# A change to a kernel

A Trainium2 kernel in raw Bass. Each change is traced through the code before it is run; then its result is given, and at the end why.

## The inputs

From the reference program:

~~~python
D_MODEL = 1024
BATCH = 1
SEQ = 256
DEPTH = 1
LRU_WIDTH = D_MODEL // 4
LRU_BLOCKS = 4
LRU_BLOCK_W = LRU_WIDTH // LRU_BLOCKS
LRU_CONV = 4
LRU_C = 8.0
GLA_HEADS = 4
GLA_DV = (D_MODEL // 4) // GLA_HEADS
GLA_DK = GLA_DV // 2
GLA_GATE_RANK = 16
GLA_TAU = 16.0
GLA_CHUNK = 64
MOBA_HEADS = 8
MOBA_DH = (D_MODEL // 2) // MOBA_HEADS
MOBA_BLOCK = 256
MOBA_TOPK = 3
MOBA_Q_CHUNK = 128
REL_BUCKETS = 32
REL_MAX_DIST = 128
D_FF = -(-8 * D_MODEL // (3 * 256)) * 256
GLA_QK_W = GLA_HEADS * GLA_DK
GLA_V_W = GLA_HEADS * GLA_DV
MOBA_W = MOBA_HEADS * MOBA_DH
D_MIX = LRU_WIDTH + GLA_V_W + MOBA_W
IN_SPLITS = (LRU_WIDTH, LRU_WIDTH, GLA_QK_W, GLA_QK_W, GLA_V_W, GLA_GATE_RANK, GLA_V_W, MOBA_W, MOBA_W, MOBA_W)
D_IN = sum(IN_SPLITS)
RMS_EPS = 1e-6
NEG_INF = -1e30
DEPTH_2 = 2
CHUNK = 64
N_A = DEPTH_2 // 2
N_B = DEPTH_2 - N_A
CONV_WIDTH = 3
N_HEADS = 16
HEAD_DIM = D_MODEL // N_HEADS
D_FF_2 = -(-8 * D_MODEL // (3 * 256)) * 256
Q_BLOCK = 128
N_MOD = 6
def setup_inputs(seed=0):
    out = dict(first_inputs(seed))
    for name, value in second_inputs(seed + 1).items():
        if name != "x":
            out[name + "_2"] = value
    return out
def setup_inputs(seed=0):
    import zlib
    import numpy as np
    out = dict(_drawn_inputs(seed))
    spreads = {}
    factors = {'post_mix_norm': 3.05,
     'pre_ffn_norm': 3.246,
     'post_ffn_norm': 4.436,
     'lru_ba': 64.0,
     'lru_bx': 44.181,
     'gla_gate_b': 8.0,
     'gla_norm': 3.808,
     'w_ada_kv_2': 3.003,
     'b_ada_kv_2': 8.0,
     'w_k_2': 4.225,
     'w_f_2': 8.0,
     'b_f_2': 6.888,
     'attn_w_q_2': 4.186}
    for name, (base, spread) in spreads.items():
        noise = np.random.default_rng([zlib.crc32(name.encode()), seed]).standard_normal(out[name].shape)
        drawn = base * np.exp(spread * noise) if base else spread * noise
        out[name] = __import__('jax').numpy.asarray(drawn.astype(out[name].dtype))
    for name, factor in factors.items():
        out[name] = (out[name] * factor).astype(out[name].dtype)
    return out
~~~

## The kernel

This version passes the check below. Parts that the changes do not touch are left out, as marked.

~~~python
import itertools
import math
import numpy as np
import concourse.bass as bass
from concourse import mybir
from concourse.alu_op_type import AluOpType as ALU
F32 = mybir.dt.float32
F32R = mybir.dt.float32r
BF16 = mybir.dt.bfloat16
ACT = mybir.ActivationFunctionType
AX = mybir.AxisListType
P = 128
S = 256
NT = S // P
D = 1024
KB = D // P
DFF = 2816
COLS = 256
TURNS = DFF // COLS
SLOT = KB * COLS
NRAW, NHL, NADA = 4, 4, 2
RMS_EPS, LN_EPS = 1e-6, 1e-5
DEEPNORM_ALPHA = 4.0 ** 0.25
# ... lines 24 to 27 left out
CHUNK = 64
# ... lines 29 to 33 left out
MIX, FFN0, CONV, FFN1, FOXKV, FOXQ, FFN2 = range(7)
# ... lines 35 to 42 left out
def half_uses():
# ... lines 44 to 47 left out
    last, half_of, free_by, side = {}, {}, {}, 0
    for use in uses:
# ... lines 50 to 57 left out
    for stage, ffn in ((CONV, 1), (FOXKV, 2)):
# ... lines 59 to 63 left out
        self.nc, self.made = nc, {}
# ... lines 65 to 85 left out
def weight_slots(t):
# ... lines 87 to 90 left out
    for name, at, more in mixer:
# ... lines 92 to 95 left out
    def ffn(n, w_gate, w_up, w_down, places):
        order = [("gate", 0), ("up", 0), ("gate", 1), ("up", 1), ("down", 0)]
        for turn in range(2, TURNS - 2):
# ... lines 99 to 101 left out
        for kind, turn in order:
            source = t_source(w_down, turn * COLS) if kind == "down" else f_source(w_gate if kind == "gate" else w_up, turn * COLS)
# ... lines 104 to 118 left out
    for name, source in fox:
# ... lines 120 to 122 left out
CHUNKS, PARTS = 14, 4
# ... lines 124 to 127 left out
    places, before, last = [], [], {}
# ... lines 129 to 133 left out
        last[place] = q
# ... lines 135 to 141 left out
class Core:
    def __init__(self, nc, t):
        self.nc, self.t, self.sig = nc, t, Signals(nc)
# ... lines 145 to 148 left out
        self.hi = sb("hi", [P, NHL, SLOT], F32R)
        self.lo = sb("lo", [P, NHL, SLOT], F32R)
        self.x_res = sb("x_res", [P, NT, D])
        self.xs_a = sb("xs_a", [P, KB, 2, S], F32R)
# ... lines 153 to 159 left out
        self.ps = nc.alloc_psum_tensor("ps", [P, 8, 512], F32)
# ... lines 161 to 165 left out
        self.norm_cols = sb("norm_cols", [P, NT, 6])
# ... lines 167 to 172 left out
        self.stats = small[:, 4:16]
        self.pairs = self.half[:, :, :, :].rearrange("p a b n -> p (a b n)").rearrange("p (a b n) -> p a b n", a=4, b=2)
        self.c_row = view(work, 0, D)
        self.scr = [view(work, 4 * D + n * D, D) for n in range(2)]
        self.row_gain = [view(work, 8 * D + n * D, D) for n in range(3)]
        self.x_of = (self.xs_a, self.xs_a, self.xs_b)
# ... lines 179 to 202 left out
        self.at = {name: n for n, (name, _, _) in enumerate(self.slots)}
        self.landings, self.before = [], []
        seen, last = [0] * NRAW, [None] * NRAW
# ... lines 206 to 218 left out
    def chunk(self, n):
        at = slice(n * KB, (n + 1) * KB)
# ... lines 221 to 223 left out
    def tokens_out(self, base):
        return [self.ps[:, base + 2 * tb:base + 2 * tb + 2, :].rearrange("p a n -> p (a n)") for tb in range(NT)]
    def modulation(self, stage, k):
        if stage == MIX:
            return self.col("pre_mix_norm", k), None
        if stage == FFN0:
            return self.col("pre_ffn_norm", k), None
        if stage == CONV:
            return self.acol(1, k), self.acol(0, k)
# ... lines 233 to 241 stand in the diff
TURN_BANK = {MIX: 4, FFN0: 0, CONV: 0, FFN1: 0, FOXKV: 0, FOXQ: 0, FFN2: 0}
# ... lines 243 to 248 stand in the diff
    sp, sig, t = c.nc.sync, c.sig, c.t
    def load(n):
        name, source, place = c.slots[n]
        if c.before[n] is not None:
            sp.wait_ge(sig("w_lo"), c.before[n] + 1)
        dst = c.raw[:, place, :].rearrange("p (k n) -> p k n", k=source.shape[1])
        if source.shape[1] * source.shape[2] < SLOT:
            dst = c.raw[:, place, :].rearrange("p (k n) -> p k n", k=KB)[:, :, 0:source.shape[2]]
        sp.dma_start(dst, source).then_inc(sig(f"w_landed{place}"), 16)
    x_view = t["x"].rearrange("a (t p) n -> p (a t) n", p=P)
    for tb in range(NT):
        sp.dma_start(c.x_res[:, tb, :], x_view[:, tb, :]).then_inc(sig(f"x_landed{tb}"), 16)
    load(0)
    sp.dma_start(c.b_f, t["b_f_2"].rearrange("(h a) -> h a", a=1)).then_inc(sig("gate_landed"), 16)
    for n in range(1, c.at["up0.0"]):
# ... lines 264 to 266 left out
    for n in range(c.at["up0.0"], c.at["up2.0"]):
# ... lines 268 to 270 left out
    for n in range(c.at["up2.0"], len(c.slots)):
        load(n)
    out = t["out"].rearrange("a (t p) n -> p (a t) n", p=P)
    for tb in range(NT):
        for side in range(2):
            part = slice(side * 512, side * 512 + 512)
            sp.wait_ge(sig("out_ok"), 2 * tb + side + 1)
            sp.dma_start(out[:, tb, part], c.x_res[:, tb, part]).then_inc(sig("out_stored"), 16)
    sp.wait_ge(sig("out_stored"), 32 * NT)
def tensor_program(c):
    pe, sig, ps, at = c.nc.tensor, c.sig, c.ps, c.at
    hi, lo, xs_a, xs_b = c.hi, c.lo, c.xs_a, c.xs_b
    def f_slot(name, bank, xs, blocks=2):
# ... lines 284 to 286 left out
        for b in range(blocks):
            out = ps[:, bank + b, :]
            for k in range(KB):
                w = slice(k * COLS + b * P, k * COLS + b * P + P)
                if k:
                    pe.matmul(out[:, 0:S], lo[:, h, w], xs[:, k, 0, :], start=False, stop=False)
                last = pe.matmul(out, hi[:, h, w], xs[:, k, :, :].rearrange("p a n -> p (a n)"), start=(k == 0), stop=(k == KB - 1))
                if not k:
                    pe.matmul(out[:, 0:S], lo[:, h, w], xs[:, k, 0, :], start=False, stop=False)
        last.then_inc(sig("w_used"), 1)
    def f_half(name, bank, xs, tb, blocks=2, stage=None):
        s = at[name]
        h, tok = s % NHL, slice(tb * P, tb * P + P)
        pe.wait_ge(sig("w_lo"), s + 1)
        for b in range(blocks):
            out = ps[:, bank + b, :].rearrange("p (a n) -> p a n", a=2)
            for k in range(KB):
                w = slice(k * COLS + b * P, k * COLS + b * P + P)
                if stage is not None and b == 0 and k % 2 == 0:
                    pe.wait_ge(sig("take_lo"), 4 * (2 * stage + tb) + k // 2 + 1)
                pe.matmul(out[:, :, tok], hi[:, h, w], xs[:, k, :, tok], start=(tb == 0 and k == 0), stop=False, skip_group_check=True)
                if tb == NT - 1:
                    last = pe.matmul(out[:, 0, :], lo[:, h, w], xs[:, k, 0, :], start=False, stop=(k == KB - 1), skip_group_check=True)
        if tb == NT - 1:
            last.then_inc(sig("w_used"), 1)
    def t_half(name, base, xs, k0, tb, first, final):
# ... lines 313 to 328 stand in the diff
    def v_slot(name, bank, xs):
        s = at[name]
        h = s % NHL
        pe.wait_ge(sig("w_lo"), s + 1)
        for tb in range(NT):
            out, tok = ps[:, bank, tb * S:tb * S + S], slice(tb * P, tb * P + P)
            for k in range(KB):
                w = slice(k * COLS, k * COLS + COLS)
# ... lines 337 to 345 stand in the diff
            tr.then_inc(sig("turned"), 1)
    def head(tile, j):
        return tile[64 * (j % 2):64 * (j % 2) + 64, j // 2, :]
    def scores_of(j, q, k, first):
        for block, n in QUERY_BLOCKS:
            tb = block // P
            last = pe.matmul(ps[:, 4 + j, block:block + n], q[:, tb * P:tb * P + P], k[:, 0:n], start=first, stop=True, skip_group_check=True)
# ... lines 353 to 359 left out
    def weigh(probs_t, values, j0, group):
        pe.wait_ge(sig("probs_t"), group + 1)
        for j in range(4):
            out = ps[64 * (j % 2):64 * (j % 2) + 64, 4, (j // 2) * S:(j // 2) * S + S]
            v = slice(64 * (j0 + j), 64 * (j0 + j) + 64)
            pe.matmul(out, values[:, 0, v], probs_t[:, j, 0:S], start=True, stop=False, skip_group_check=True)
            last = pe.matmul(out[:, P:S], values[:, 1, v], probs_t[:, j, S:S + P], start=False, stop=True, skip_group_check=True)
        last.then_inc(sig("weighed"), 1)
# ... lines 368 to 375 stand in the diff
        f_half(names[2], banks[2], xs, 1)
    def gate(n, turn_):
        pe.wait_ge(sig("gate_sum"), n * TURNS + turn_)
        f_slot(f"gate{n}.{turn_}", gate_bank(turn_), c.x_of[n])
    def up(n, turn_):
        pe.wait_ge(sig("up_sum"), n * TURNS + turn_)
        f_slot(f"up{n}.{turn_}", 6, c.x_of[n])
# ... lines 383 to 385 left out
    def down(n, turn_):
        for tb in range(NT):
            down_half(n, turn_, tb)
    def feed_forward(n):
# ... lines 390 to 396 left out
        for turn_ in (TURNS - 2, TURNS - 1):
            gate(n, turn_)
# ... lines 399 to 406 stand in the diff
    pe.wait_ge(sig("f_sum"), SUM["g_lr"])
    f_slot("mq0", 0, xs_a)
# ... lines 409 to 438 left out
        last = pe.matmul(ps[:, n // 2, (n % 2) * S:(n % 2) * S + S], c.wab[:, n, :], c.xc[:, n % 2, :], start=True, stop=True)
# ... lines 440 to 455 left out
    for tb in range(NT):
        last = pe.transpose(ps[:, 6, tb * P:(tb + 1) * P], c.klast[:, tb * P:(tb + 1) * P], c.ident[:, :])
    last.then_inc(sig("klast_turned"), 1)
    pe.wait_ge(sig("klast_t"), 1)
    for n, (bank, to) in enumerate(((6, 0), (7, 0), (6, S))):
        rows = slice(64 * (n % 2), 64 * (n % 2) + 64)
        last = pe.matmul(ps[:, bank, to:to + S], c.klast_t[rows, n // 2, :], c.gv[rows, n // 2, :], start=True, stop=True)
# ... lines 463 to 467 left out
    first = True
    for hp in range(2):
        for n in range(1, 4):
            pe.matmul(ps[:, 4, hp * S + n * CHUNK:hp * S + (n + 1) * CHUNK], c.state[:, n - 1, hp * P:(hp + 1) * P],
                      c.qd[:, n * CHUNK:(n + 1) * CHUNK], start=first, stop=False, skip_group_check=True)
            first = False
    for h in range(4):
        for pr in range(2):
            last = pe.matmul(ps[64 * (h % 2):64 * (h % 2) + 64, 4, (h // 2) * S + pr * P:(h // 2) * S + (pr + 1) * P],
                             c.gv[:, pr, 64 * h:64 * h + 64], c.attn[:, 2 * h + pr, :], start=False, stop=True, skip_group_check=True)
# ... lines 478 to 482 left out
    t_half("w_out0", 0, xs_b, 0, 0, False, False)
    pe.wait_ge(sig("split_lo"), SPLIT["gla"])
# ... lines 485 to 504 stand in the diff
        if held:
            pe.wait_ge(sig("f_sum"), SUM[names[held[-1]]])
# ... lines 507 to 512 left out
    pe.wait_ge(sig("split_lo"), SPLIT["conv2"])
    t_half("conv_out2", 0, xs_b, 4, 0, False, False)
    pe.wait_ge(sig("split_lo"), SPLIT["conv3"])
# ... lines 516 to 542 stand in the diff
    pe.wait_ge(sig("take_lo"), 4 * (2 * FOXQ + 0) + 4)
    f_slot("zf", 0, xs_a, 1)
    pe.wait_ge(sig("take_lo"), 4 * (2 * FOXQ + 1) + 4)
    f_slot("k0", FOX_BANK["k0"], xs_a)
    pe.wait_ge(sig("f_sum"), SUM["zf"])
    f_slot("q0", FOX_BANK["q0"], xs_b)
    pe.wait_ge(sig("f_sum"), SUM["k0"])
    f_slot("q1", FOX_BANK["q1"], xs_b)
    def fox_scores(g):
        for n, j in enumerate(HEAD_ORDER):
# ... lines 553 to 556 left out
            bank = ps[:, 4 + j, :]
            pe.matmul(bank[:, 0:P + S], c.pick[:, 4 * g + j:4 * g + j + 1].to_broadcast([P, P]), c.minus_f[:, :],
                      start=True, stop=False, skip_group_check=True)
            pe.matmul(bank.rearrange("p (a n) -> p a n", a=2)[:, :, 0:P], c.ident16[:, :], c.mask16[:, None, :].to_broadcast([P, 2, P]),
                      start=False, stop=False, skip_group_check=True)
# ... lines 562 to 608 left out
    t_half("fo2", 0, xs_a, 4, 0, False, False)
    pe.wait_ge(sig("split_lo"), SPLIT["fox3"])
    t_half("fo3", 0, xs_a, 6, 0, False, True)
# ... lines 612 to 621 stand in the diff
    down_half(2, TURNS - 1, 0)
    for turn_ in range(TURNS - 3, TURNS):
        down_half(2, turn_, 1)
def scalar_program(c):
    act, sig, t, ps, at, half = c.nc.scalar, c.sig, c.t, c.ps, c.at, c.half
    xs = {"a": c.xs_a, "b": c.xs_b}
    steps = [0]
    def step(instruction):
        steps[0] += 1
        instruction.then_inc(sig("act_step"), 1)
        act.wait_ge(sig("act_step"), steps[0])
    def high(n):
        name, _, place = c.slots[n]
        act.wait_ge(sig(f"w_landed{place}"), c.landings[n])
        if n >= NHL:
            act.wait_ge(sig("w_used"), n - NHL + 1)
        act.activation(c.hi[:, n % NHL, :], c.raw[:, place, :], ACT.Copy).then_inc(sig("w_hi"), 1)
    def half_free(use):
        for name, value in HALF_FREE[use]:
            act.wait_ge(sig(name), value)
# ... lines 642 to 648 stand in the diff
                if shift is None:
                    made = act.activation(c.pairs[:, p, k, :], src, ACT.Copy, scale=scale)
                else:
                    made = act.activation(c.pairs[:, p, k, :], src, ACT.Identity, scale=scale, bias=shift)
            return made
        def high_part(p):
            act.activation(dst[:, 2 * p:2 * p + 2, 0, tok], c.pairs[:, p, :, :], ACT.Copy).then_inc(sig("take_hi"), 1)
        half_free(("take", stage, tb))
        made = scaled(1)
        act.wait_ge(sig("take_tmp"), 2 * (2 * stage + tb) + 1)
        high_part(0)
        step(made)
        high_part(1)
        made = scaled(3)
        act.wait_ge(sig("take_tmp"), 2 * (2 * stage + tb) + 2)
        high_part(2)
        step(made)
        high_part(3)
    def f_low(name, bank, scale=1.0):
        half_free(("f_sum", name))
        act.wait_ge(sig("w_used"), at[name] + 1)
        act.activation(half[:, HALF_OF[name], :, :], ps[:, bank:bank + 2, S:2 * S], ACT.Copy, scale=scale).then_inc(sig("f_low"), 1)
    def f_low16(name, bank):
        half_free(("f_sum", name))
        act.wait_ge(sig("w_used"), at[name] + 1)
        act.activation(half[0:16, HALF_OF[name], 0, :], ps[0:16, bank, S:2 * S], ACT.Copy).then_inc(sig("f_low"), 1)
    def v_copy(name, bank, dst):
        act.wait_ge(sig("w_used"), at[name] + 1)
        act.activation(dst, ps[:, bank, :].rearrange("p (a n) -> p a n", a=NT), ACT.Copy).then_inc(sig("v_copied"), 1)
    def exps(probs, tile, group):
        neg, total = tile[:, 0:8], tile[:, 8:16]
        act.wait_ge(sig("neg_max"), group + 1)
        for j in range(4):
            for tb, (block, n) in enumerate(QUERY_BLOCKS):
                e = act.activation(probs[:, j, block:block + n], probs[:, j, block:block + n], ACT.Exp,
                                   bias=neg[:, tb * 4 + j:tb * 4 + j + 1], accum_out=total[:, tb * 4 + j:tb * 4 + j + 1])
# ... lines 685 to 692 left out
    def split_high(dst, k, source):
        act.activation(dst[:, k:k + 2, 0, :], source, ACT.Copy).then_inc(sig("split_hi"), 1)
    def weighed_high(dst, k, group):
        act.wait_ge(sig("weighed"), group + 1)
# ... lines 697 to 715 stand in the diff
        def gate_low(turn_):
            act.wait_ge(sig("w_used"), at[f"gate{n}.{turn_}"] + 1)
            if turn_:
                act.wait_ge(sig("gate_sum"), n * TURNS + turn_)
            bank = gate_bank(turn_)
            act.activation(half[:, 0, :, :], ps[:, bank:bank + 2, S:2 * S], ACT.Copy).then_inc(sig("gate_low"), 1)
# ... lines 722 to 724 left out
        def up_low(turn_):
            act.wait_ge(sig("w_used"), at[f"up{n}.{turn_}"] + 1)
# ... lines 727 to 794 left out
    step(act.activation(c.ee, c.ee, ACT.Exp, scale=-1.0))
# ... lines 796 to 811 left out
        last = act.activation(c.ri[:, n, :], ps[:, n // 2, (n % 2) * S:(n % 2) * S + S], ACT.Sigmoid,
                              bias=c.col("lru_ba" if n < 2 else "lru_bx", n % 2))
# ... lines 814 to 816 left out
    act.activation(c.sv[0], c.sv[0], ACT.Exp, scale=-1.0).then_inc(sig("lam_exp"), 1)
# ... lines 818 to 825 left out
    act.activation(c.e_neg, c.cum, ACT.Exp, scale=-1.0).then_inc(sig("gla_exp"), 1)
    last_cum = c.cum.rearrange("p (c n) -> p c n", n=CHUNK)[:, :, CHUNK - 1]
    for n in range(NCH):
        part = slice(n * CHUNK, (n + 1) * CHUNK)
        last = act.activation(c.e_last[:, part], c.cum[:, part], ACT.Exp, scale=-1.0, bias=c.cum[:, (n + 1) * CHUNK - 1:(n + 1) * CHUNK])
# ... lines 831 to 835 left out
    act.activation(c.klast_t, ps[:, 6, 0:S].rearrange("p (a n) -> p a n", a=NT), ACT.Copy).then_inc(sig("klast_t"), 1)
# ... lines 837 to 839 left out
        last = act.activation(c.tt[:, b, :], c.ri[:, b, :], ACT.Tanh, scale=c.sv[3][:, b:b + 1])
# ... lines 841 to 846 left out
    act.activation(c.osq, out_gla, ACT.Square).then_inc(sig("gla_sq"), 1)
# ... lines 848 to 850 left out
    act.activation(c.gelu, c.gelu, ACT.Sigmoid, scale=2.0 * math.sqrt(2.0 / math.pi)).then_inc(sig("gelu_sig"), 1)
# ... lines 852 to 859 left out
    high(at["gate0.0"])
    act.wait_ge(sig("split_lo"), SPLIT["gla"])
    rms_squares(0, 1, "w_out256")
    normed_squares(0, 1)
    high(at["up0.0"])
# ... lines 865 to 871 stand in the diff
    high(at["v0"])
    act.wait_ge(sig("mods"), 2)
    take(CONV, 0)
    rms_squares(1, 2, "down0.10")
    high(at["b0"])
    take(CONV, 1)
    high(at["c1"])
    n = at["c0"]
    for j in range(4):
        for m, kind in enumerate("cvb"):
# ... lines 882 to 887 left out
    high(at["gate1.0"])
    ln_squares(0, 0)
    high(at["up1.0"])
    act.wait_ge(sig("folded"), 1)
    take(FFN1, 0)
    high(at["gate1.1"])
# ... lines 894 to 908 left out
    act.wait_ge(sig("w_used"), at["down1.10"] + 1)
# ... lines 910 to 914 left out
    act.wait_ge(sig("w_used"), at["fv3"] + 1)
    act.activation(c.vN[:, 1, :], c.tokens_out(4)[1], ACT.Copy).then_inc(sig("fox_v_act"), 1)
    def fox_exps(g):
        neg, total = c.soft[:, 0:8], c.soft[:, 8:16]
# ... lines 919 to 936 left out
    step(act.activation(c.ef, c.ef, ACT.Exp, scale=-1.0))
# ... lines 938 to 942 left out
        last = act.activation(c.minus_f[0:16, block:block + n], c.ff[:, 0:n], ACT.Copy, scale=-1.0)
# ... lines 944 to 982 left out
def vector_program(c):
    dve, sig, ps, at, half = c.nc.vector, c.sig, c.ps, c.at, c.half
    xs = {"a": c.xs_a, "b": c.xs_b}
    steps = [0]
    muls = [0]
    def mark(instruction):
        steps[0] += 1
        instruction.then_inc(sig("dve_step"), 1)
    def settle():
        dve.wait_ge(sig("dve_step"), steps[0])
    def step(instruction):
        mark(instruction)
        settle()
    def low(n):
        h, place = n % NHL, c.slots[n][2]
        dve.wait_ge(sig("w_hi"), n + 1)
        dve.tensor_tensor(c.lo[:, h, :], c.raw[:, place, :], c.hi[:, h, :].bitcast(F32), ALU.subtract).then_inc(sig("w_lo"), 1)
    def half_free(use):
        for name, value in HALF_FREE[use]:
            dve.wait_ge(sig(name), value)
    def take(stage, tb):
        dst, tok = xs[TAKE_TO[stage]], slice(tb * P, tb * P + P)
        def scaled(p):
            for k in range(2):
                scale, shift = c.modulation(stage, 2 * p + k)
                src = c.turned_pair(stage, tb, p, k)
                if shift is None:
                    made = dve.tensor_scalar(c.pairs[:, p, k, :], src, scale, None, ALU.mult)
                else:
                    made = dve.tensor_scalar(c.pairs[:, p, k, :], src, scale, shift, ALU.mult, ALU.add)
            made.then_inc(sig("take_tmp"), 1)
        def low_part(p):
            dve.wait_ge(sig("take_hi"), 4 * (2 * stage + tb) + p + 1)
# ... lines 1016 to 1024 stand in the diff
        dve.wait_ge(sig("f_low"), SUM[name])
        dve.tensor_tensor(dst, ps[:, bank:bank + 2, 0:S], half[:, HALF_OF[name], :, :], ALU.add).then_inc(sig("f_sum"), 1)
    def f_sum16(name, bank, dst):
        dve.wait_ge(sig("f_low"), SUM[name])
        dve.tensor_tensor(dst, ps[0:16, bank, 0:S], half[0:16, HALF_OF[name], 0, :], ALU.add).then_inc(sig("f_sum"), 1)
    def ada_step(q):
        chunk, part = divmod(q, PARTS)
        place = ADA_PLACE[q]
        total, bias = c.chunk(chunk)
        dve.wait_ge(sig(f"ada_landed{place}"), 16 * ADA_PLACE[:q + 1].count(place))
        for b in range(2):
            w = c.ada_raw[:, place, b * D:(b + 1) * D]
            dve.scalar_tensor_tensor(w, w, 1.0, c.c_row, ALU.mult, ALU.mult,
                                     accum_out=total[:, 2 * part + b:2 * part + b + 1]).then_inc(sig("ada_mul"), 1)
        if part == PARTS - 1:
            dve.wait_ge(sig("ada_mul"), 2 * (q + 1))
            dve.scalar_tensor_tensor(total, total, 1.0 if chunk in SCALES else 0.0, bias, ALU.add, ALU.add).then_inc(sig("mods"), 1)
    def fold(slot, ln, layer, scale_chunk):
        g, b = (c.columns(ln + x, layer * KB, KB) for x in ("_g_2", "_b_2"))
        sc = c.ada_cols[:, scale_chunk * KB:(scale_chunk + 1) * KB]
        sh = c.ada_cols[:, (scale_chunk - 1) * KB:scale_chunk * KB]
        dve.tensor_tensor(c.folded[:, slot, 0, :], g, sc, ALU.mult)
        step(dve.tensor_tensor(c.folded[:, slot, 1, :], b, sc, ALU.mult))
# ... lines 1048 to 1076 stand in the diff
            dve.wait_ge(sig("row0_landed"), 16 * (2 + stage))
            dve.wait_ge(sig("row2_landed"), 16 * (2 + stage))
        if add:
            dve.wait_ge(sig("residual"), 4 * stage + part)
            made = dve.tensor_tensor(c.x_res[:, tb, :], c.scr[tb], c.row_gain[2], ALU.add)
        else:
            made = dve.tensor_tensor(c.scr[tb], c.scr[tb], c.row_gain[0], ALU.mult)
        made.then_inc(sig("residual"), 1)
    def logits(probs, tile, group, write, order=HEAD_ORDER):
        for j in order:
            dve.wait_ge(sig("scores"), 4 * group + PLACE[j] + 1)
            for tb, (block, n) in enumerate(QUERY_BLOCKS):
# ... lines 1089 to 1091 left out
        for tb, (block, n) in enumerate(QUERY_BLOCKS):
# ... lines 1093 to 1095 left out
    def divide(probs, tile, group):
        total = tile[:, 8:16]
        dve.wait_ge(sig("exps"), group + 1)
        step(dve.reciprocal(total, total))
# ... lines 1100 to 1104 left out
    def split_low(dst, k, source, name):
        dve.wait_ge(sig("split_hi"), SPLIT[name])
        dve.tensor_tensor(dst[:, k:k + 2, 1, :], source, dst[:, k:k + 2, 0, :].bitcast(F32), ALU.subtract).then_inc(sig("split_lo"), 1)
# ... lines 1108 to 1120 left out
    def feed_forward(n):
        stage = FFN_STAGE[n]
# ... lines 1123 to 1127 left out
        def gate_sum(turn_):
# ... lines 1129 to 1131 left out
            bank = gate_bank(turn_)
            dve.tensor_tensor(c.gg[:, 0, :, :], ps[:, bank:bank + 2, 0:S], half[:, 0, :, :], ALU.add).then_inc(sig("gate_sum"), 1)
        def up_sum(turn_):
# ... lines 1135 to 1137 left out
            dve.tensor_tensor(c.gg[:, 1, :, :], ps[:, 6:8, 0:S], half[:, 1, :, :], ALU.add).then_inc(sig("up_sum"), 1)
# ... lines 1139 to 1191 left out
    for tb in range(NT):
        dve.wait_ge(sig(f"x_landed{tb}"), 16)
        dve.scalar_tensor_tensor(c.scr[tb], c.x_res[:, tb, :], 1.0, c.x_res[:, tb, :], ALU.mult, ALU.mult,
# ... lines 1195 to 1201 stand in the diff
    take(MIX, 1)
    low(1)
    low(2)
# ... lines 1205 to 1210 left out
    dve.tensor_scalar(c.zz, ps[:, 5, 0:S], c.col("gla_gate_b"), None, ALU.add).then_inc(sig("gate_z_ok"), 1)
# ... lines 1212 to 1216 left out
    def moba_logits(g):
        def write(j, tb, out, scores):
            bias = c.moba_bias[:, 4 * g + j, :] if tb else c.moba_bias[:, 4 * g + j, P:S]
            return dve.scalar_tensor_tensor(out, scores, DH ** -0.5, bias, ALU.mult, ALU.add)
# ... lines 1221 to 1237 left out
    for n in range(NCH):
        part = slice(n * CHUNK, (n + 1) * CHUNK)
        made = dve.tensor_tensor_scan(c.cum[:, part], c.ones, c.zz[:, part], 0.0, ALU.mult, ALU.add)
# ... lines 1241 to 1262 left out
        made = dve.tensor_scalar(c.kd[:, h, :], c.zz, c.head_cols[:, h:h + 1], None, ALU.mult)
# ... lines 1264 to 1268 left out
        made = dve.tensor_tensor(c.attn[:, 4 * n:4 * n + 4, :], ps[:, 4 + n, :].rearrange("p (a n) -> p a n", a=4),
                                 c.gla_mask[:, None, :].to_broadcast([P, 4, P]), ALU.mult)
# ... lines 1271 to 1278 left out
    for h in range(4):
        part = c.state[:, :, 64 * h:64 * h + 64]
        made = dve.tensor_scalar(part, part, c.head_cols[:, h:h + 1], None, ALU.mult)
# ... lines 1282 to 1295 left out
        made = dve.tensor_tensor_scan(c.hh[:, b, :], c.aa[:, b, :], c.uu[:, b, :], 0.0, ALU.mult, ALU.add)
    mark(made)
    dve.wait_ge(sig("gla_sums"), 1)
    dve.tensor_scalar(c.osq, ps[:, 5, :].rearrange("p (a n) -> p a n", a=2), 1.0 / 64, RMS_EPS, ALU.mult, ALU.add).then_inc(sig("gla_ms"), 1)
# ... lines 1300 to 1308 left out
        made = dve.scalar_tensor_tensor(c.oo[:, b, :], c.oo[:, b, :], c.col("gla_norm", b), c.gsig[:, b, :], ALU.mult, ALU.mult)
# ... lines 1310 to 1365 left out
    low(at["up1.0"])
    dve.wait_ge(sig("folded"), 1)
    take(FFN1, 0)
    ln_sum(0, 1, 3, "conv_out3")
    low(at["gate1.1"])
    ln_scale(0, 1, 10)
    take(FFN1, 1)
# ... lines 1373 to 1376 left out
    ln_sum(1, 0, 4, "down1.10")
# ... lines 1378 to 1380 left out
    take(FOXKV, 0)
    ln_sum(1, 1, 4, "down1.10")
    low(at["fv2"])
    ln_scale(1, 1, 12)
    low(at["fv3"])
    take(FOXKV, 1)
    dve.wait_ge(sig("w_used"), at["down1.10"] + 1)
    take(FOXQ, 0)
# ... lines 1389 to 1395 stand in the diff
    f_sum16("zf", 0, c.zf)
    dve.wait_ge(sig("f_sum"), SUM["zf"])
    dve.tensor_scalar(c.zf, c.zf, c.b_f, None, ALU.add).then_inc(sig("fox_z"), 1)
    residual(1, 1)
    low(at["q1"])
    f_sum("k0", FOX_BANK["k0"], c.kT[:, 0:2, :])
# ... lines 1402 to 1406 left out
    dve.tensor_tensor_scan(c.ff, c.one, c.zf, 0.0, ALU.mult, ALU.add).then_inc(sig("fox_cum"), 1)
# ... lines 1408 to 1411 left out
        made = dve.scalar_tensor_tensor(c.minus_f[32:48, block:block + n], c.ff[:, 0:n], -1.0, c.minus_f[0:16, block:block + n].bitcast(F32),
                                        ALU.mult, ALU.subtract)
    made.then_inc(sig("minus_f_ok"), 1)
    def q_sum(g):
        bank = FOX_BANK[f"q{g}"]
        dve.wait_ge(sig("f_low"), SUM[f"q{g}"])
        dve.scalar_tensor_tensor(c.qT[g], ps[:, bank:bank + 2, 0:S], DH ** -0.5, half[:, HALF_OF[f"q{g}"], :, :], ALU.mult, ALU.add).then_inc(sig("f_sum"), 1)
# ... lines 1419 to 1426 left out
    def fox_divide(g):
        total = c.soft[:, 8:16]
# ... lines 1429 to 1475 left out
    ln_sum(2, 0, 6, "fo3")
    low(at["gate2.0"])
    ln_scale(2, 0, 13)
    low(at["up2.0"])
    dve.wait_ge(sig("folded"), 4)
    take(FFN2, 0)
    ln_sum(2, 1, 6, "fo3")
    low(at["gate2.1"])
    ln_scale(2, 1, 14)
    take(FFN2, 1)
    feed_forward(2)
# ... lines 1487 to 1493 stand in the diff
        mark(dve.scalar_tensor_tensor(c.x_res[:, tb, :], c.scr[tb], shift, c.row_gain[0], ALU.add, ALU.mult))
        dve.wait_ge(sig("rstd"), 15 + tb)
        settle()
        for side in range(2):
            part = slice(side * 512, side * 512 + 512)
            dve.scalar_tensor_tensor(c.x_res[:, tb, part], c.x_res[:, tb, part], r, c.row_gain[2][:, part],
                                     ALU.mult, ALU.add).then_inc(sig("out_ok"), 1)
def gpsimd_program(c):
    nc, pool, sig, t = c.nc, c.nc.gpsimd, c.sig, c.t
    steps = [0]
    def step(instruction):
        steps[0] += 1
        instruction.then_inc(sig("pool_step"), 1)
        pool.wait_ge(sig("pool_step"), steps[0])
    def ada_load(q):
        place = ADA_PLACE[q]
        if ADA_BEFORE[q] is not None:
            pool.wait_ge(sig("ada_mul"), 2 * (ADA_BEFORE[q] + 1))
        pool.dma_start(c.ada_raw[:, place, :].rearrange("p (k n) -> p k n", k=2), t["ada"][q].rearrange("p (k n) -> p k n", k=2)).then_inc(sig(f"ada_landed{place}"), 16)
    def row_load(n, source):
# ... lines 1514 to 1527 stand in the diff
        for tb in range(NT):
            ln_rstd(tb, 6 + 2 * stage + tb + 1)
    def gate_row(n, chunk):
# ... lines 1531 to 1534 left out
        if n:
            pool.wait_ge(sig("ln_mean"), 2 * n)
        row_load(1, t["gate_rows"][n])
    def feed_forward(n):
        stage = FFN_STAGE[n]
# ... lines 1540 to 1542 left out
    flat = bass.AP(tensor=t["c_2"].tensor, offset=t["c_2"].offset, ap=[[0, P], [1, D]])
# ... lines 1544 to 1546 left out
    for tb in range(NT):
        pool.wait_ge(sig("x_squares"), tb + 1)
        step(pool.tensor_scalar(c.stats[:, 4 + tb:5 + tb], c.stats[:, 4 + tb:5 + tb], 1.0 / D, None, ALU.mult))
        rstd(c.stats[:, 6 + tb:7 + tb], c.stats[:, 4 + tb:5 + tb], RMS_EPS)
    pool.wait_ge(sig("turned"), 4)
# ... lines 1552 to 1569 left out
    step(pool.tensor_tensor(sv[3], sv[3], sv[4], ALU.add))
    pool.tensor_scalar(sv[3], sv[3], 4.0, None, ALU.mult).then_inc(sig("lru_decay"), 1)
    pool.wait_ge(sig("lru_tanh"), 1)
    pool.tensor_scalar(c.aa, c.tt, -1.0, 1.0, ALU.mult, ALU.add).then_inc(sig("lru_1mt"), 1)
# ... lines 1574 to 1577 left out
    step(pool.tensor_scalar(c.gelu, c.gelu, 0.044715, 1.0, ALU.mult, ALU.add))
# ... lines 1579 to 1589 left out
    rms_rstd(1, 4, 4)
    row_load(0, t["post_ffn_norm"][0])
    feed_forward(0)
# ... lines 1593 to 1599 stand in the diff
    for n in range(2):
        ada_load(q + n)
    for n in range(2, 5):
# ... lines 1603 to 1612 left out
    pool.affine_select(out=c.causal, in_=c.causal, compare_op=ALU.is_ge, fill=NEG, base=0, pattern=[[-1, P]],
# ... lines 1614 to 1645 left out
def laid_out(inputs):
# ... lines 1647 to 1654 left out
    for g in range(4):
        part = slice(64 * (g % 2), 64 * (g % 2) + 64)
# ... lines 1657 to 1686 left out
~~~

## The check

Each version is built for the chip and then run in the instruction-level simulator with its race detector on. The run must end, and the outputs must be finite and agree with the reference within bounds. A version can fail by a data race, a semaphore race, a deadlock, NaN or inf, wrong values, a read of memory that it has not written, or a refusal by the build. The simulator fills memory that was never written with NaN and refuses most reads of bytes that still belong to an earlier tile.

## Change 1, to the kernel above

~~~diff
--- before.py
+++ after.py
@@ -233,9 +233,9 @@
         n = 1 if stage == FOXQ else 0
         return self.folded[:, n, 0, k:k + 1], self.folded[:, n, 1, k:k + 1]
     def norm_pieces(self, tb):
-        return [self.norm_cols[:, tb, n:n + 1] for n in range(5)]
+        return [self.norm_cols[:, tb, n:n + 1] for n in range(6)]
     def turned_pair(self, stage, tb, p, k):
-        bank, at = TURN_BANK[stage] + 2 * tb + p % 2, (p // 2) * S + k * P
+        bank, at = TURN_BANK[stage] + 2 * tb + p // 2, (p % 2) * S + k * P
         return self.ps[:, bank, at:at + P]
 TAKE_TO = {MIX: "a", FFN0: "a", CONV: "a", FFN1: "a", FOXKV: "a", FOXQ: "b", FFN2: "b"}
 TURN_OF = {MIX: 0, FFN0: 1, CONV: 2, FFN1: 3, FOXKV: 4, FOXQ: 4, FFN2: 5}
@@ -243,6 +243,11 @@
 FFN_STAGE = (FFN0, FFN1, FFN2)
 CONV_BANK = dict(zip(("c0", "v0", "b0", "c1", "v1", "b1", "c2", "v2", "b2", "c3", "v3", "b3"), (4, 6, 0, 2, 4, 6, 0, 2, 4, 0, 6, 4)))
 FOX_BANK = {"k0": 2, "q0": 0, "q1": 2, "k1": 0, "k2": 2, "k3": 0, "q2": 2, "q3": 0}
+SIDES = (slice(0, 512), slice(512, 1024))
+def side_done(c, tb, side, seam, name):
+    if tb == NT - 1 and side == 1:
+        return c.sig("w_used"), c.at[name] + 1
+    return c.sig("side_done"), 3 * (seam - 1) + 2 * tb + side + 1
 def gate_bank(turn):
     return 0 if turn == 1 else 4
 def sync_program(c):
@@ -313,16 +318,21 @@
         s = at[name]
         h, tok = s % NHL, slice(tb * P, tb * P + P)
         pe.wait_ge(sig("w_lo"), s + 1)
-        for k in range(2):
-            for xpart, wpart, side in ((0, hi, 0), (0, hi, 1), (0, lo, 0), (0, lo, 1), (1, hi, 0), (1, hi, 1)):
-                w = wpart[:, h, k * D + side * 512:k * D + side * 512 + 512]
-                last = pe.matmul(ps[:, base + 2 * tb + side, :], xs[:, k0 + k, xpart, tok], w,
-                                 start=first and k == 0 and xpart == 0 and wpart is hi,
-                                 stop=final and k == 1 and xpart == 1, skip_group_check=True)
+        parts = [(k, xpart, wpart, side) for k in range(2) for xpart, wpart, side in
+                 ((0, hi, 0), (0, hi, 1), (0, lo, 0), (0, lo, 1), (1, hi, 0), (1, hi, 1))]
+        if final:
+            parts.sort(key=lambda part: part[3])
+        for n, (k, xpart, wpart, side) in enumerate(parts):
+            w = wpart[:, h, k * D + side * 512:k * D + side * 512 + 512]
+            last = pe.matmul(ps[:, base + 2 * tb + side, :], xs[:, k0 + k, xpart, tok], w,
+                             start=first and k == 0 and xpart == 0 and wpart is hi,
+                             stop=final and k == 1 and xpart == 1, skip_group_check=True)
+            if final and n == 5:
+                last.then_inc(sig("side_done"), 1)
         if tb == NT - 1:
             last.then_inc(sig("w_used"), 1)
         elif final:
-            last.then_inc(sig("block0_done"), 1)
+            last.then_inc(sig("side_done"), 1)
     def t_slot(name, base, xs, k0, first):
         for tb in range(NT):
             t_half(name, base, xs, k0, tb, first, False)
@@ -337,9 +347,10 @@
                 for n, (xpart, weights) in enumerate(((0, hi[:, h, w]), (0, lo[:, h, w]), (1, hi[:, h, w]))):
                     last = pe.matmul(out, xs[:, k, xpart, tok], weights, start=(k == 0 and n == 0), stop=(k == KB - 1 and n == 2))
         last.then_inc(sig("w_used"), 1)
-    def turn(stage, source, tb):
-        for first in range(2):
-            for p in (first, first + 2):
+    def turn(stage, source, tb, ready, value):
+        for side in range(2):
+            pe.wait_ge(sig(ready), value + side)
+            for p in (2 * side, 2 * side + 1):
                 for k in range(2):
                     feature = (2 * p + k) * P
                     tr = pe.transpose(c.turned_pair(stage, tb, p, k), source[:, feature:feature + P], c.ident[:, :])
@@ -368,8 +379,7 @@
     def first_slots(names, banks, xs, stage, ready, value, source):
         f_half(names[0], banks[0], xs, 0, 2, stage)
         f_half(names[1], banks[1], xs, 0)
-        pe.wait_ge(sig(ready), value)
-        turn(stage, source, 1)
+        turn(stage, source, 1, ready, value)
         f_half(names[2], banks[2], xs, 0)
         f_half(names[0], banks[0], xs, 1, 2, stage)
         f_half(names[1], banks[1], xs, 1)
@@ -399,8 +409,7 @@
             up(n, turn_)
     pe.wait_ge(sig("masks_landed"), 16)
     for tb in range(NT):
-        pe.wait_ge(sig("normed"), tb + 1)
-        turn(MIX, c.scr[tb], tb)
+        turn(MIX, c.scr[tb], tb, "normed", 2 * tb + 1)
     f_half("g_lr", 0, xs_a, 0, 1, MIX)
     f_half("g_lr", 0, xs_a, 1, 1, MIX)
     f_slot("gqk", 2, xs_a)
@@ -485,20 +494,18 @@
     t_half("w_out256", 0, xs_b, 2, 0, False, True)
     t_half("w_out768", 0, xs_b, 6, 1, False, False)
     t_half("w_out0", 0, xs_b, 0, 1, False, False)
-    pe.wait_ge(sig("normed"), 3)
-    turn(FFN0, c.scr[0], 0)
+    turn(FFN0, c.scr[0], 0, "normed", 5)
     t_half("w_out256", 0, xs_b, 2, 1, False, True)
-    first_slots(("gate0.0", "up0.0", "gate0.1"), (4, 6, 0), c.x_of[0], FFN0, "normed", 4, c.scr[1])
+    first_slots(("gate0.0", "up0.0", "gate0.1"), (4, 6, 0), c.x_of[0], FFN0, "normed", 7, c.scr[1])
     feed_forward(0)
     down_half(0, TURNS - 3, 0)
     down_half(0, TURNS - 2, 0)
     down_half(0, TURNS - 1, 0)
     down_half(0, TURNS - 3, 1)
     down_half(0, TURNS - 2, 1)
-    pe.wait_ge(sig("x_added"), 3)
-    turn(CONV, c.x_res[:, 0, :], 0)
+    turn(CONV, c.x_res[:, 0, :], 0, "x_added", 5)
     down_half(0, TURNS - 1, 1)
-    first_slots(("c0", "v0", "b0"), (4, 6, 0), xs_a, CONV, "x_added", 4, c.x_res[:, 1, :])
+    first_slots(("c0", "v0", "b0"), (4, 6, 0), xs_a, CONV, "x_added", 7, c.x_res[:, 1, :])
     names = list(CONV_BANK)
     for n in range(3, 12):
         held = [m for m in range(n) if CONV_BANK[names[m]] == CONV_BANK[names[n]]]
@@ -516,27 +523,24 @@
     t_half("conv_out3", 0, xs_b, 6, 0, False, True)
     t_half("conv_out1", 0, xs_b, 2, 1, False, False)
     t_half("conv_out2", 0, xs_b, 4, 1, False, False)
-    pe.wait_ge(sig("normed"), 5)
-    turn(FFN1, c.scr[0], 0)
+    turn(FFN1, c.scr[0], 0, "normed", 9)
     t_half("conv_out3", 0, xs_b, 6, 1, False, True)
     pe.wait_ge(sig("f_sum"), SUM["b3"])
-    first_slots(("gate1.0", "up1.0", "gate1.1"), (4, 6, 0), c.x_of[1], FFN1, "normed", 6, c.scr[1])
+    first_slots(("gate1.0", "up1.0", "gate1.1"), (4, 6, 0), c.x_of[1], FFN1, "normed", 11, c.scr[1])
     feed_forward(1)
     down_half(1, TURNS - 3, 0)
     down_half(1, TURNS - 2, 0)
     down_half(1, TURNS - 1, 0)
     down_half(1, TURNS - 3, 1)
     down_half(1, TURNS - 2, 1)
-    pe.wait_ge(sig("normed"), 7)
-    turn(FOXKV, c.scr[0], 0)
+    turn(FOXKV, c.scr[0], 0, "normed", 13)
     down_half(1, TURNS - 1, 1)
     def fox_values(n, tb):
         pe.wait_ge(sig("take_lo"), 4 * (2 * FOXKV + tb) + n + 1)
         t_half(f"fv{n}", 4, xs_a, 2 * n, tb, n == 0, n == 3)
     for n in range(3):
         fox_values(n, 0)
-    pe.wait_ge(sig("normed"), 8)
-    turn(FOXKV, c.scr[1], 1)
+    turn(FOXKV, c.scr[1], 1, "normed", 15)
     fox_values(3, 0)
     for n in range(4):
         fox_values(n, 1)
@@ -612,10 +616,9 @@
     t_half("fo0", 0, xs_a, 0, 1, True, False)
     t_half("fo1", 0, xs_a, 2, 1, False, False)
     t_half("fo2", 0, xs_a, 4, 1, False, False)
-    pe.wait_ge(sig("normed"), 9)
-    turn(FFN2, c.scr[0], 0)
+    turn(FFN2, c.scr[0], 0, "normed", 17)
     t_half("fo3", 0, xs_a, 6, 1, False, True)
-    first_slots(("gate2.0", "up2.0", "gate2.1"), (4, 6, 0), c.x_of[2], FFN2, "normed", 10, c.scr[1])
+    first_slots(("gate2.0", "up2.0", "gate2.1"), (4, 6, 0), c.x_of[2], FFN2, "normed", 19, c.scr[1])
     feed_forward(2)
     down_half(2, TURNS - 3, 0)
     down_half(2, TURNS - 2, 0)
@@ -642,7 +645,7 @@
     def take(stage, tb):
         dst, tok = xs[TAKE_TO[stage]], slice(tb * P, tb * P + P)
         def scaled(p):
-            act.wait_ge(sig("turned"), 4 * TURN_OF[stage] + 2 * tb + 2)
+            act.wait_ge(sig("turned"), 4 * TURN_OF[stage] + 2 * tb + p // 2 + 1)
             for k in range(2):
                 scale, shift = c.modulation(stage, 2 * p + k)
                 src = c.turned_pair(stage, tb, p, k)
@@ -697,19 +700,20 @@
         split_high(dst, k, ps[:, 4, :].rearrange("p (a n) -> p a n", a=2))
     def mean_square(dst, source, total, **more):
         act.activation(dst, source, ACT.Square, scale=1.0 / 32, accum_out=total, **more).then_inc(sig("squares"), 1)
-    def block_done(tb, held, name):
-        if tb == 0:
-            act.wait_ge(sig("block0_done"), held)
-        else:
-            act.wait_ge(sig("w_used"), at[name] + 1)
-    def rms_squares(tb, held, name):
-        block_done(tb, held, name)
-        mean_square(c.scr[tb], c.tokens_out(0)[tb], c.stats[:, tb:tb + 1])
+    def rms_squares(tb, seam, name):
+        for side, part in enumerate(SIDES):
+            act.wait_ge(*side_done(c, tb, side, seam, name))
+            made = act.activation(c.scr[tb][:, part], c.tokens_out(0)[tb][:, part], ACT.Square, scale=1.0 / 32,
+                                  accum_out=c.stats[:, 8 * side + tb:8 * side + tb + 1])
+        made.then_inc(sig("squares"), 1)
     def normed_squares(tb, added):
-        act.wait_ge(sig("x_added"), added)
-        mean_square(c.scr[tb], c.x_res[:, tb, :], c.stats[:, 4 + tb:5 + tb])
+        for side, part in enumerate(SIDES):
+            act.wait_ge(sig("x_added"), added + side)
+            made = act.activation(c.scr[tb][:, part], c.x_res[:, tb, part], ACT.Square, scale=1.0 / 32,
+                                  accum_out=c.stats[:, 4 + 6 * side + tb:5 + 6 * side + tb])
+        made.then_inc(sig("squares"), 1)
     def ln_squares(stage, tb):
-        total, minus_mean, sq, r, shift = c.norm_pieces(tb)
+        total, minus_mean, sq, r, shift, more = c.norm_pieces(tb)
         act.wait_ge(sig("ln_mean"), 2 * stage + tb + 1)
         mean_square(c.tokens_out(0)[tb], c.scr[tb], sq, bias=minus_mean)
     def feed_forward(n):
@@ -865,7 +869,7 @@
     take(FFN0, 0)
     rms_squares(1, 1, "w_out256")
     high(at["gate0.1"])
-    normed_squares(1, 2)
+    normed_squares(1, 3)
     take(FFN0, 1)
     feed_forward(0)
     rms_squares(0, 2, "down0.10")
@@ -1016,9 +1020,9 @@
             dve.tensor_tensor(dst[:, 2 * p:2 * p + 2, 1, tok], c.pairs[:, p, :, :], dst[:, 2 * p:2 * p + 2, 0, tok].bitcast(F32),
                               ALU.subtract).then_inc(sig("take_lo"), 1)
         half_free(("take", stage, tb))
-        dve.wait_ge(sig("turned"), 4 * TURN_OF[stage] + 2 * tb + 1)
-        scaled(0)
-        scaled(2)
+        for p in (0, 2):
+            dve.wait_ge(sig("turned"), 4 * TURN_OF[stage] + 2 * tb + p // 2 + 1)
+            scaled(p)
         for p in range(4):
             low_part(p)
     def f_sum(name, bank, dst):
@@ -1048,29 +1052,35 @@
         dve.tensor_tensor(c.folded[:, slot, 1, :], c.folded[:, slot, 1, :], sh, ALU.add).then_inc(sig("folded"), 1)
     def add_rms(tb, rstd, gain):
         dve.wait_ge(sig("rstd"), rstd)
-        step(dve.scalar_tensor_tensor(c.scr[tb], c.tokens_out(0)[tb], c.stats[:, 2 + tb:3 + tb], gain, ALU.mult, ALU.mult))
-        dve.tensor_tensor(c.x_res[:, tb, :], c.x_res[:, tb, :], c.scr[tb], ALU.add).then_inc(sig("x_added"), 1)
+        for part in SIDES:
+            mark(dve.scalar_tensor_tensor(c.scr[tb][:, part], c.tokens_out(0)[tb][:, part], c.stats[:, 2 + tb:3 + tb], gain[:, part], ALU.mult, ALU.mult))
+        for side, part in enumerate(SIDES):
+            dve.wait_ge(sig("dve_step"), steps[0] - 1 + side)
+            dve.tensor_tensor(c.x_res[:, tb, part], c.x_res[:, tb, part], c.scr[tb][:, part], ALU.add).then_inc(sig("x_added"), 1)
     def pre_norm(tb, rstd):
         dve.wait_ge(sig("rstd"), rstd)
-        dve.tensor_scalar(c.scr[tb], c.x_res[:, tb, :], c.stats[:, 6 + tb:7 + tb], None, ALU.mult).then_inc(sig("normed"), 1)
-    def ln_sum(stage, tb, held, name):
-        total, minus_mean, sq, r, shift = c.norm_pieces(tb)
+        for part in SIDES:
+            dve.tensor_scalar(c.scr[tb][:, part], c.x_res[:, tb, part], c.stats[:, 6 + tb:7 + tb], None, ALU.mult).then_inc(sig("normed"), 1)
+    def ln_sum(stage, tb, seam, name):
+        total, minus_mean, sq, r, shift, more = c.norm_pieces(tb)
         if stage:
             dve.wait_ge(sig("residual"), 4 * stage)
         if tb == 0:
             dve.wait_ge(sig("row1_landed"), 16 * (stage + 1))
-            dve.wait_ge(sig("block0_done"), held)
-        else:
-            dve.wait_ge(sig("w_used"), at[name] + 1)
-        step(dve.tensor_tensor(c.scr[tb], c.tokens_out(0)[tb], c.row_gain[1], ALU.mult))
-        step(dve.scalar_tensor_tensor(c.scr[tb], c.x_res[:, tb, :], DEEPNORM_ALPHA, c.scr[tb], ALU.mult, ALU.add, accum_out=total))
-        dve.tensor_scalar(minus_mean, total, -1.0 / (32 * D), None, ALU.mult).then_inc(sig("ln_mean"), 1)
+        for side, part in enumerate(SIDES):
+            dve.wait_ge(*side_done(c, tb, side, seam, name))
+            step(dve.tensor_tensor(c.scr[tb][:, part], c.tokens_out(0)[tb][:, part], c.row_gain[1][:, part], ALU.mult))
+            mark(dve.scalar_tensor_tensor(c.scr[tb][:, part], c.x_res[:, tb, part], DEEPNORM_ALPHA, c.scr[tb][:, part], ALU.mult, ALU.add,
+                                          accum_out=(total, more)[side]))
+        settle()
+        dve.tensor_scalar(minus_mean, total, more, -1.0 / (32 * D), ALU.add, ALU.mult).then_inc(sig("ln_mean"), 1)
     def ln_scale(stage, tb, rstd):
-        total, minus_mean, sq, r, shift = c.norm_pieces(tb)
+        total, minus_mean, sq, r, shift, more = c.norm_pieces(tb)
         dve.wait_ge(sig("rstd"), rstd)
         dve.wait_ge(sig("ln_mean"), 2 * stage + tb + 1)
         step(dve.scalar_tensor_tensor(shift, minus_mean, 32.0, r, ALU.mult, ALU.mult))
-        dve.tensor_scalar(c.scr[tb], c.scr[tb], r, shift, ALU.mult, ALU.add).then_inc(sig("normed"), 1)
+        for part in SIDES:
+            dve.tensor_scalar(c.scr[tb][:, part], c.scr[tb][:, part], r, shift, ALU.mult, ALU.add).then_inc(sig("normed"), 1)
     def residual(stage, part):
         tb, add = divmod(part, 2)
         if part == 0:
@@ -1195,7 +1205,8 @@
                                  accum_out=c.stats[:, 4 + tb:5 + tb]).then_inc(sig("x_squares"), 1)
     for tb in range(NT):
         dve.wait_ge(sig("rstd"), tb + 1)
-        dve.tensor_scalar(c.scr[tb], c.x_res[:, tb, :], c.stats[:, 6 + tb:7 + tb], None, ALU.mult).then_inc(sig("normed"), 1)
+        for part in SIDES:
+            dve.tensor_scalar(c.scr[tb][:, part], c.x_res[:, tb, part], c.stats[:, 6 + tb:7 + tb], None, ALU.mult).then_inc(sig("normed"), 1)
     low(0)
     dve.wait_ge(sig("cols_landed"), 16)
     take(MIX, 0)
@@ -1389,7 +1400,7 @@
     low(at["zf"])
     take(FOXQ, 1)
     low(at["k0"])
-    dve.wait_ge(sig("block0_done"), 5)
+    dve.wait_ge(*side_done(c, 0, 1, 5, "fv3"))
     dve.tensor_copy(c.vN[:, 0, :], c.tokens_out(4)[0]).then_inc(sig("fox_v"), 1)
     low(at["q0"])
     residual(1, 0)
@@ -1487,7 +1498,7 @@
     dve.wait_ge(sig("row0_landed"), 16 * 5)
     dve.wait_ge(sig("row2_landed"), 16 * 5)
     for tb in range(NT):
-        total, minus_mean, sq, r, shift = c.norm_pieces(tb)
+        total, minus_mean, sq, r, shift, more = c.norm_pieces(tb)
         ln_sum(3, tb, 7, "down2.10")
         dve.wait_ge(sig("ln_mean"), 6 + tb + 1)
         step(dve.tensor_scalar(shift, minus_mean, 32.0, None, ALU.mult))
@@ -1514,14 +1525,18 @@
         flat = bass.AP(tensor=source.tensor, offset=source.offset, ap=[[0, P], [1, D]])
         with nc.allow_non_contiguous_dma(reason="one row on all partitions"):
             pool.dma_start(c.row_gain[n], flat).then_inc(sig(f"row{n}_landed"), 16)
-    def rstd(dst, mean_square, eps):
-        step(pool.tensor_scalar(dst, mean_square, eps, None, ALU.add))
+    def rstd(dst, mean_square, eps, more=None):
+        if more is None:
+            step(pool.tensor_scalar(dst, mean_square, eps, None, ALU.add))
+        else:
+            step(pool.tensor_scalar(dst, mean_square, more, eps, ALU.add, ALU.add))
         pool.tensor_tensor(dst, dst, c.pow_half[:, 0:1], ALU.pow).then_inc(sig("rstd"), 1)
     def rms_rstd(tb, squares, at_):
         pool.wait_ge(sig("squares"), squares)
-        rstd(c.stats[:, at_ + 2 + tb:at_ + 3 + tb], c.stats[:, at_ + tb:at_ + tb + 1], RMS_EPS)
+        more = (10 if at_ else 8) + tb
+        rstd(c.stats[:, at_ + 2 + tb:at_ + 3 + tb], c.stats[:, at_ + tb:at_ + tb + 1], RMS_EPS, c.stats[:, more:more + 1])
     def ln_rstd(tb, squares):
-        total, minus_mean, sq, r, shift = c.norm_pieces(tb)
+        total, minus_mean, sq, r, shift, more = c.norm_pieces(tb)
         pool.wait_ge(sig("squares"), squares)
         rstd(r, sq, LN_EPS)
     def ln_rstds(stage):
@@ -1593,7 +1608,7 @@
     gate_row(0, 2)
     rms_rstd(0, 5, 0)
     rms_rstd(1, 6, 0)
-    pool.wait_ge(sig("x_added"), 4)
+    pool.wait_ge(sig("x_added"), 8)
     row_load(0, t["ln1_g_2"][0])
     row_load(2, t["ln1_b_2"][0])
     q = ADA_AT[CONV]
~~~

### Trace

1. Hunks, in order.
- `norm_pieces` returns six columns. `turned_pair` moves from bank `+ p % 2` to bank `+ p // 2`.
- `SIDES` and `side_done` are new; semaphore `side_done` replaces `block0_done`.
- `t_half` sorts its parts by side when `final`. `turn` goes side by side and waits on `ready` at `value + side`.
- `first_slots` and the seven direct calls of `turn` get new `normed` / `x_added` values.
- Scalar `take` waits per side. `rms_squares` and `normed_squares` are split, with totals in `stats` columns 8 to 11.
- Vector `take`, `add_rms`, `pre_norm`, `ln_sum`, `ln_scale` and the first norms are split by side. The `vN` copy waits on `side_done`.
- Pool `rstd` adds a second total. The `x_added` wait becomes 8.

2. Columns. `norm_cols` is `[P, NT, 6]`, so index 5 exists. `c.stats = small[:, 4:16]` has 12 columns. `rms_squares` writes 0, 1, 8, 9, and `normed_squares` writes 4, 5, 10, 11. The rstd outputs are 2, 3, 6, 7. Pool reads `more = (10 if at_ else 8) + tb`: 8 and 9 for `at_` 0, 10 and 11 for `at_` 4. The indices agree. Any other user of columns 8 to 11 would stand in left-out lines.

3. Does `side_done` count correctly? For tb 0 of a final slot, n = 5 is the last of six side-0 parts and increments once; the end increments again through `elif final`. For tb 1, n = 5 increments and the end goes to `w_used`. That is three per seam. The helper gives seam 1: 1, 2, 3; seam 5: 13, 14, 15; seam 7: 19, 20, 21. The seams in PE order are w_out256, down0.10, conv_out3, down1.10, fv3, fo3, down2.10. The callers pass 1, 2, 3, 4, 5, 6, 7. `side_done(c, 0, 1, 5, "fv3")` waits for 14, which is tb 0 complete.

4. Does the sort break accumulation? It is stable, so each side keeps k 0 before k 1. `stop` lands on k 1, xpart 1, once per side. The final slots come after a slot that opened the group, as in `t_half("fo0", 0, xs_a, 0, 1, True, False)`. Sums are unchanged.

5. `normed` values. The first norms give 1 to 4, and `turn(MIX, ..., 2 * tb + 1)` waits 1, 2 then 3, 4. `pre_norm` gives 5 to 8, waited as 5 and 7 plus side. `ln_scale` gives 9 to 12, 13 to 16 and 17 to 20; the calls use 9, 11, 13, 15, 17, 19. `x_added`: the first seam gives 1 to 4, matched by `normed_squares(0, 1)` and `(1, 3)`. The second gives 5 to 8, matched by CONV 5 and 7 and Pool 8. No cycle appears.

6. `add_rms` on Vector. Two marked multiplies take `dve_step` to N-1 and N. The first add waits `steps[0] - 1`, the second waits `steps[0]`. Vector is a strict FIFO, so N-1 is met by the side-0 multiply. CONV's side-0 turn waits `x_added` 5 and writes only bank 0, whose last read was that multiply. Side 1 waits 6 and writes bank 1. Both are covered.

7. `ln_sum`. Each side's product is settled by `step` before the accumulating instruction reads it. `settle()` stands before `tensor_scalar(minus_mean, total, more, -1.0 / (32 * D), ALU.add, ALU.mult)`. This gives (total + more) · -1/(32D), with a `[P, 1]` scalar in SBUF. For side 0 Vector reads bank 0 while PE finishes bank 1: different banks, so no collision. Pool's `tensor_scalar(dst, mean_square, more, eps, ALU.add, ALU.add)` is also an SBUF operation on `[P, 1]` operands.

8. Squares. ACT reads side 0 of the tokens after `side_done`; PE is by then in the other bank. Only the side-1 instruction increments `squares`. ACT is FIFO, and the Pool wait values stay one per block. `normed_squares` overwrites a side of `scr` only after the matching add has incremented `x_added`, so that add's read is over.

9. `turn` and `take`. Before, p 0 and 2 lay in bank B and p 1 and 3 in bank B+1. Vector's `scaled(0)`, `scaled(2)` read only B, and ACT's `scaled(1)`, `scaled(3)` only B+1. Now `TURN_BANK[stage] + 2 * tb + p // 2` puts p 0 and 1 in B, p 2 and 3 in B+1. For MIX tb 0: p 0 is bank 4 columns 0:256, p 1 is bank 4 columns 256:512, and p 2, 3 are bank 5. PE's side 1 writes bank 5 while bank 4 is read, so PE is separate.

10. Are ACT and Vector kept apart within bank 4? Vector waits `turned` at `4 * TURN_OF[stage] + 2 * tb + p // 2 + 1` = 1 and reads p 0. ACT waits the same expression with p = 1, also 1, and reads p 1. ACT's wait on `take_tmp` stands after `made = scaled(1)`, so it does not hold that read. Vector waits for `take_hi` only in `low_part`, after both its reads. `half_free(("take", stage, tb))` may delay either engine, but its values concern the reuse of `half`, and both engines call it with the same use. No printed wait orders the two reads.

11. Is a read beside a read harmless? The bytes differ and neither is written. However, the Trainium skill's PSUM page states that two different engines on one bank and quadrant collide, ScalarE read with VectorE read included, even at disjoint columns, and that colliding readers mostly get wrong data. All 128 partitions are touched by both. The second pair behaves alike: `scaled(2)` and `scaled(3)` both wait for 2 and both read bank 5. ACT's second read is held only by `take_tmp` +1 and `step`; Vector can already be in `scaled(2)`.

12. Later stages. FFN0, CONV, FFN1 and FFN2 repeat this in banks 0 to 3. FOXKV and FOXQ read the same turned banks, with `TURN_OF` 4 for both. For FOXQ `turned` is long met, so nothing on PE's side spaces the engines. Reuse of banks 0 and 1 by `f_half(names[2], ...)` is safe: `f_half(names[0], ..., stage)` first waits for all four `take_lo` of tb 0, which follow both engines' reads.

13. Weighing. Counts, columns, operands and accumulation agree everywhere printed. The one thing lost is the bank separation between Scalar and Vector in `take`, first met in MIX tb 0 with both engines released by the same `turned` increment. The forecast is a PSUM bank conflict there. The main doubt is whether the detector counts two reads of disjoint columns as a conflict; if it does not, no other printed fault remains.

Verdict before the run: it fails with a data race (chance of passing: 45 in 100).

### Result

The version failed with a data race.

~~~text
PsumBankConflict: PSUM bank conflict (core 0): DVE READ(ps) and the earlier Activation READ(ps) both use PSUM bank 4, partitions 0-31, and nothing orders them: the earlier instruction is Activation instruction #7 and engine DVE is only synchronized with Activation instructions through #5.
Prior Instruction I-366 : ACT Activation out=[dt.float32@half_set+384:[[1024, 128], [1, 128]]] in=[dt.float32@ps_set+2432:[[4096, 128], [1, 128]], 0, dt.float32@cols_set+3:[[235, 128], [1, 1]], 0] func=ActivationFunctionType.Copy  update:S[act_step]++1
Current Instruction I-1699 : DVE TensorScalarPtr wait:S[turned]>=1 out=[dt.float32@half_set:[[1024, 128], [1, 128]]] in=[dt.float32@ps_set+2048:[[4096, 128], [1, 128]], dt.float32@cols_set:[[235, 128], [1, 1]]] op0=AluOpType.mult reverse0=False op1=AluOpType.bypass reverse1=False apply_transpose=False is_tensor_scalar_addr=False is_scalar_tensor_tensor=False is_tensor_tensor_scan=False negate_second_output=False 
~~~

## Trying a fix

Steps 10 and 11 found it: `ps_set+2432` is ACT's pair 1 and `ps_set+2048` is DVE's pair 0, both in bank 4, released by `turned` 1. Each side's bank needs one reader: Vector scales pairs 0 and 1, Scalar 2 and 3, in every stage.

~~~diff
--- before.py
+++ after.py
@@ -658,13 +658,11 @@
             act.activation(dst[:, 2 * p:2 * p + 2, 0, tok], c.pairs[:, p, :, :], ACT.Copy).then_inc(sig("take_hi"), 1)
         half_free(("take", stage, tb))
-        made = scaled(1)
         act.wait_ge(sig("take_tmp"), 2 * (2 * stage + tb) + 1)
         high_part(0)
-        step(made)
+        act.wait_ge(sig("take_tmp"), 2 * (2 * stage + tb) + 2)
         high_part(1)
-        made = scaled(3)
-        act.wait_ge(sig("take_tmp"), 2 * (2 * stage + tb) + 2)
+        scaled(2)
+        step(scaled(3))
         high_part(2)
-        step(made)
         high_part(3)
     def f_low(name, bank, scale=1.0):
@@ -1021,5 +1019,5 @@
                               ALU.subtract).then_inc(sig("take_lo"), 1)
         half_free(("take", stage, tb))
-        for p in (0, 2):
+        for p in (0, 1):
             dve.wait_ge(sig("turned"), 4 * TURN_OF[stage] + 2 * tb + p // 2 + 1)
             scaled(p)
~~~

Vector again reads only the even turned banks and Scalar only the odd ones, while each bank still belongs to one side of `turn`. `take_tmp` keeps two increments and `take_hi` four per block; `step(scaled(3))` covers both Scalar pairs. Scalar waits only for Vector scaling that needs no Scalar result, so no cycle arises. The remaining risk lies in unprinted users of `stats` columns 8 to 11 and in unprinted waits, which the early stop hid. Chance of passing: 83 in 100.

The patched version passed the check.

The passing run confirms that one reading engine per turned bank removes the conflict; it was not run on a chip. The patch cures the fault and keeps the split by side. It gives up an overlap: Scalar scales nothing until Vector's pairs 0 and 1 are made. "Scalar waits only for Vector scaling" is too narrow: `scaled` also waits for `turned`, and `half_free` for left-out values.

## Why change 1 failed

The deciding rule is in the Trainium skill's PSUM page: two engines on one bank and quadrant collide, reads included, unless something orders them. By that page a chip would be harmed too wherever the two reads overlap in time, with a collision error and mostly wrong data. Before the change, `p % 2` in the bank term protected these lines: it gave Vector's pairs one bank and Scalar's the other.

The trace in hindsight. The forecast was right. Steps 9 and 10 decided it, with the new bank term recomputed and no order found between the two engines' reads, and step 11 supplied the rule. The result settles the doubt in step 13: the checker does count two reads of disjoint columns. The failing run stopped before the second pair of step 11 and the later stages of step 12, so it shows nothing of them; the patched version covers them with the same two edits. Its pass supports the counts of steps 2 to 8 in the simulator, though no run tested those hunks alone. Step 8's `squares` count and the "No cycle appears" of step 5 rest partly on left-out lines.

To carry over. When a change remaps which pieces share a PSUM bank, list for each bank which engine reads or writes which piece, and treat two unordered accesses by different engines to one bank and quadrant as a possible collision, even when both are reads and the columns are disjoint.
